# A change to a kernel

A Trainium2 kernel in raw Bass. Each change is traced through the code before it is run; then its result is given, and at the end why.

## The inputs

From the reference program:

~~~python
D_MODEL = 1024
BATCH = 1
SEQ = 256
DEPTH = 4
N_MIXERS = 3
N_A_LAYERS = (DEPTH + 2) // 3
N_B_LAYERS = (DEPTH + 1) // 3
N_C_LAYERS = DEPTH // 3
RMS_EPS = 1e-6
A_EXPAND = 128
A_HEADS = D_MODEL // A_EXPAND
A_HEAD_V = D_MODEL // A_HEADS
A_CHUNK = 64
B_HEAD_DIM = 128
B_HEADS = D_MODEL // B_HEAD_DIM
B_BLOCK = 256
B_TOPK = 3
B_QUERY_BLOCK = 128
REL_BUCKETS = 32
REL_MAX_DISTANCE = 1024
C_WINDOWS = (2, 4, 8, 16)
C_GROUPS = len(C_WINDOWS)
C_GROUP_DIM = D_MODEL // C_GROUPS
D_FF = 4 * D_MODEL
kernel_name = "hybrid_hgrn2_moba_pool_decoder"
_drawn_inputs = setup_inputs
def setup_inputs(seed: int = 0) -> dict:
    key = jax.random.key(seed)
    ks = jax.random.split(key, 16)
    def nrm(k, shape, fan_in):
        return jax.random.normal(k, shape, jnp.float32) * (fan_in ** -0.5)
    def gain(k, shape, s=0.05):
        return 1.0 + s * jax.random.normal(k, shape, jnp.float32)
    return {
        'x': jax.random.normal(ks[0], (BATCH, SEQ, D_MODEL), jnp.float32),
        'norm_mix': gain(ks[1], (DEPTH, D_MODEL)),
        'norm_mlp': gain(ks[2], (DEPTH, D_MODEL)),
        'norm_final': gain(ks[3], (D_MODEL,)),
        'a_w_in': nrm(ks[4], (N_A_LAYERS, D_MODEL, 4 * D_MODEL), D_MODEL),
        'a_lower_bound': jax.random.normal(ks[5], (N_A_LAYERS, A_HEADS * A_EXPAND), jnp.float32),
        'a_head_norm': gain(ks[6], (N_A_LAYERS, A_HEAD_V)),
        'a_w_out': nrm(ks[7], (N_A_LAYERS, D_MODEL, D_MODEL), D_MODEL),
        'b_w_qkv': nrm(ks[8], (N_B_LAYERS, D_MODEL, 3 * D_MODEL), D_MODEL),
        'b_w_out': nrm(ks[9], (N_B_LAYERS, D_MODEL, D_MODEL), D_MODEL),
        'rel_bias': 0.3 * jax.random.normal(ks[10], (REL_BUCKETS, B_HEADS), jnp.float32),
        'c_w_group': nrm(ks[11], (N_C_LAYERS, C_GROUPS, C_GROUP_DIM, C_GROUP_DIM), C_GROUP_DIM),
        'c_scale': gain(ks[12], (N_C_LAYERS, D_MODEL), 0.1),
        'mlp_w1': nrm(ks[13], (DEPTH, D_MODEL, D_FF), D_MODEL),
        'mlp_w2': nrm(ks[14], (DEPTH, D_FF, D_MODEL), D_FF),
    }
def setup_inputs(seed=0):
    import zlib
    import numpy as np
    out = dict(_drawn_inputs(seed))
    spreads = {}
    factors = {'a_lower_bound': 3.053}
    for name, (base, spread) in spreads.items():
        noise = np.random.default_rng([zlib.crc32(name.encode()), seed]).standard_normal(out[name].shape)
        drawn = base * np.exp(spread * noise) if base else spread * noise
        out[name] = __import__('jax').numpy.asarray(drawn.astype(out[name].dtype))
    for name, factor in factors.items():
        out[name] = (out[name] * factor).astype(out[name].dtype)
    return out
~~~

## The kernel

This version passes the check below. Parts that the changes do not touch are left out, as marked.

~~~python
from contextlib import ExitStack
import numpy as np
import concourse.bass as bass
from concourse import mybir
P = 128
ALU = mybir.AluOpType
ACT = mybir.ActivationFunctionType
AX = mybir.AxisListType
F32 = mybir.dt.float32
F32R = mybir.dt.float32r
U8 = mybir.dt.uint8
SEQ, D, DFF, DEPTH, HEADS, BUCKETS = 256, 1024, 4096, 4, 8, 32
KT = D // P
TT = SEQ // P
CH = 512
NCH = DFF // CH
# ... lines 17 to 60 left out
class Chain:
    def __init__(self, eng, sem):
        self.eng, self.own, self.counts, self.last = eng, sem, {}, None
    def did(self, ins, sem=None, value=None):
        key = "own" if sem is None else sem.name
        self.counts[key] = self.counts.get(key, 0) + 1 if value is None else value
        ins.then_inc(self.own if sem is None else sem, 1)
        self.last = (self.own if sem is None else sem, self.counts[key])
    def settle(self):
        if self.last:
            self.eng.wait_ge(*self.last)
def build_decoder(nc, x, norm_mix, norm_mlp, norm_final, a_w_in, a_lower_bound, a_head_norm, a_w_out,
# ... lines 73 to 81 left out
    for layer in range(DEPTH):
# ... lines 83 to 96 left out
    for layer in range(DEPTH):
# ... lines 98 to 104 left out
    with ctx:
        def sb(name, shape, dt=F32):
            return ctx.enter_context(nc.sbuf_tensor(name, shape, dt))
        def sem(name):
            return ctx.enter_context(nc.semaphore(name))
        raw = sb("raw", [P, 2, 2, 2048])
        whi = sb("whi", [P, 2, 2, 2048], F32R)
        wlo = sb("wlo", [P, 2, 2, 2048], F32R)
        xT = sb("xT", [P, KT, SEQ])
        hn = sb("hn", [P, KT, SEQ])
# ... lines 115 to 117 left out
        ident = sb("ident", [P, P])
        ones = sb("ones", [P, P])
# ... lines 120 to 125 left out
        tab = sb("tab", [BUCKETS + 1, HEADS])
# ... lines 127 to 130 left out
        def carve(at, *dims):
            n = int(np.prod(dims))
            v = arena[:, at:at + n]
            names = "abc"[:len(dims)]
            if len(dims) == 1:
                return v
            return v.rearrange(f"p ({' '.join(names)}) -> p {' '.join(names)}", **dict(zip(names[1:], dims[1:])))
        oh = arena_r[:, 0:2048].rearrange("p (a b) -> p a b", a=HEADS)
        ol = arena_r[:, 2048:4096].rearrange("p (a b) -> p a b", a=HEADS)
        scaled = carve(2048, 2, 512)
        act_u = carve(0, 2, 512)
        act_s = carve(1024, 2, 512)
        hh = arena_r[:, 0:2048].rearrange("p (a b c) -> p a b c", a=2, b=4)
        hl = arena_r[:, 2048:4096].rearrange("p (a b c) -> p a b c", a=2, b=4)
        kT = carve(0, HEADS, SEQ)
        qT = carve(2048, HEADS, SEQ)
        v = carve(4096, TT, D)
        lfh = arena_r[:, 0:2048].rearrange("p (a b) -> p a b", a=2)
        lfl = arena_r[:, 2048:4096].rearrange("p (a b) -> p a b", a=2)
        decay_in = carve(6144, 16 * P)
        masks_in = carve(8192, 10, P)
        def by_quad(at):
            return carve(at, 2 * TT * 4 * P).rearrange("p (q t h x) -> p q t h x", q=2, t=TT, h=4)
        kq, qq = by_quad(0), by_quad(2048)
        scratch = [(carve(6144 + 1024 * s, 512), carve(6656 + 1024 * s, 512)) for s in range(2)]
        hn_flat = hn[:, :, :].rearrange("p a b -> p (a b)")
        E = [hn_flat, carve(6144, 2048)]
        pair_ops = [(carve(8192 + 1024 * s, 512), carve(8704 + 1024 * s, 512)) for s in range(2)]
        C0, C1 = carve(10240, D), carve(11264, D)
        att = carve(10240, 4, 3, P)
        cmb = carve(11776, 4, P)
        gate_s = carve(12288, 512)
        gz = [carve(at, 512) for at in (0, 512, 2048, 2560)]
        def halves(flat, at, m, swap):
            if swap:
                at, step = at + 512, m - 512
            else:
                step = m + 512
            return bass.AP(tensor=flat.tensor, offset=flat.offset + at,
                           ap=[list(flat.ap[0]), [2 * m, 256 // m], [step, 2], [1, m]])
        bias = carve(6144, HEADS, SEQ)
        bh = arena_r[:, 0:2048].rearrange("p (a b) -> p a b", a=HEADS)
        bl = arena_r[:, 2048:4096].rearrange("p (a b) -> p a b", a=HEADS)
        probs = carve(8192, 2, 3 * P)
        pT = carve(9216, HEADS, 3 * P)
        flip_in = carve(12416, P)
        bias_row = arena[0:HEADS, 12288:12800]
        gain_rows = arena[0:82, 12288:12288 + P]
        bucket = arena[0:BUCKETS + 1, 4096:4608]
# ... lines 180 to 185 stand in the diff
        lb_a = carve(6144, D)
        hb_pair = ctx.enter_context(nc.psum_tensor("hb", [P, 2, 512], F32))
        hb = [hb_pair[:, i, :] for i in range(2)]
        acc = [ctx.enter_context(nc.psum_tensor(f"acc{i}", [P, 512], F32)) for i in range(4)]
        misc_pair = ctx.enter_context(nc.psum_tensor("misc", [P, 2, 512], F32))
        misc = [misc_pair[:, i, :] for i in range(2)]
        bias_dram = nc.dram_tensor("bias_rows", [HEADS, 2 * SEQ], F32, kind="Internal").ap()
# ... lines 193 to 199 stand in the diff
        low_sb, summed, scaled_done, hh_done, hl_done = (sem("low_sb"), sem("summed"), sem("scaled_done"), sem("hh_done"),
                                                         sem("hl_done"))
        act_chain, dve_chain, pool_chain = sem("act_chain"), sem("dve_chain"), sem("pool_chain")
        const_in, lb_loaded, tab_in, inv_in, x_in, decay_loaded = (sem("const_in"), sem("lb_loaded"), sem("tab_in"), sem("inv_in"), sem("x_in"),
                                    sem("decay_loaded"))
        pool_const, gains_T, gains_sb = sem("pool_const"), sem("gains_T"), sem("gains_sb")
        xT_mm = sem("xT_mm")
        decay_ready = sem("decay_ready")
        gate_act, gate_dve = sem("gate_act"), sem("gate_dve")
        k_tok, kT_mm, kT_sb = sem("k_tok"), sem("kT_mm"), sem("kT_sb")
        lf_ready = sem("lf_ready")
        e_mm, ex_done, p_done, g_mm, g_read, cross_sb = (sem("e_mm"), sem("ex_done"), sem("p_done"),
                                                         sem("g_mm"), sem("g_read"), sem("cross_sb"))
        diag_mm, diag_read, part_done, att_zero = sem("diag_mm"), sem("diag_read"), sem("part_done"), sem("att_zero")
        o_mm, osq_done, oms_mm, ors_done, on_done, oh_done, ol_done = (
            sem("o_mm"), sem("osq_done"), sem("oms_mm"), sem("ors_done"), sem("on_done"), sem("oh_done"),
            sem("ol_done"))
        bias_row_mm, bias_row_sb, bias_out, bias_in, bh_done, bl_done = (
            sem("bias_row_mm"), sem("bias_row_sb"), sem("bias_out"), sem("bias_in"), sem("bh_done"), sem("bl_done"))
        s_mm, smax, sexp, sscaled, p_mm, p_sb = (sem("s_mm"), sem("smax"), sem("sexp"), sem("sscaled"),
                                                 sem("p_mm"), sem("p_sb"))
        silu_done = sem("silu_done")
        band_loaded, yh_done, yl_done, pool_mm = sem("band_loaded"), sem("yh_done"), sem("yl_done"), sem("pool_mm")
        out_mm, out_sb, out_dma = sem("out_mm"), sem("out_sb"), sem("out_dma")
        block = ctx.enter_context(nc.Block())
        def w_k(t, g, kt, lo, hi):
            return t[:, g % 2, kt // 4, kt % 4 * CH + lo:kt % 4 * CH + hi]
        def w_b(t, g, kt, f):
            return t[:, g % 2, kt // 2, kt % 2 * D + f * P:kt % 2 * D + (f + 1) * P]
        def mix_norm(layer):
            return 2 * layer
        def gain_col(n, f):
            if n == 2 * DEPTH:
# ... lines 233 to 236 left out
        def used(g):
            for layer in range(DEPTH):
                for name in ("in", "out", "mlp"):
                    at = first_group.get(f"{name}{layer}")
                    if at is None or g < at:
                        continue
                    k, b = g - at, first_bank[f"{name}{layer}"]
# ... lines 244 to 247 left out
                    elif k == 2 * NCH - 1:
                        found = acc_ready, 4 * (layer + 1), 0
                    elif k > 1 and k % 2 == 0:
                        found = down_done, (NCH - 1) * layer + k // 2, 2
                    else:
                        found = bank_ready, b + 2 * (k if k < 2 else (k + 1) // 2) + 2, 4
            return found
        def o_count(layer):
            return {0: 0, 1: 4, 3: 8}[layer]
        o_banks = [misc[0], misc[1], acc[2], acc[3]]
        ms_banks = [acc[0], acc[1], acc[0], acc[1]]
        out_banks = [hb[0], hb[1], misc[0], misc[1]]
        up_pairs = [hb_pair, misc_pair]
        def ms_bank(n):
            return acc[3] if n % 2 else misc[0]
        after_quarter = [(0,), (1,), (2, 3), (4,), (5,), (6, 7), (8,), (9,), (10, 11), (12,), (13,), (14, 15), (), (), (), ()]
        def wait_level_taken(eng, j, level):
            quad, at = divmod(level, 8)
            if at == 7:
                eng.wait_ge(cross_sb, 2 * j + quad + 1)
            else:
                eng.wait_ge(g_read, 14 * j + 7 * quad + at + 1)
        @block.sync
        def _(sp):
# ... lines 272 to 277 left out
            def load(g, src=None):
                for u in range(2):
                    if g >= 2:
                        sp.wait_ge(lo_done, 2 * (g - 2) + u + 1)
# ... lines 282 to 287 left out
            def w2_src(layer, j):
                return [mlp_w2[layer, j * CH + u * 256:j * CH + (u + 1) * 256, :].rearrange("(k p) n -> p k n", p=P)
                        for u in range(2)]
            for layer in range(DEPTH):
                for g in range(first_group[f"in{layer}"], first_group[f"mlp{layer}"]):
# ... lines 293 to 299 left out
                    if layer == 1 and g == first_group["in1"] + 2:
                        sp.wait_ge(bias_out, 16)
                        sp.dma_start(bias, bass.AP(tensor=bias_dram.tensor, offset=0,
                                                   ap=[[1, P], [2 * SEQ, HEADS], [1, SEQ]])).then_inc(bias_in, 16)
# ... lines 304 to 307 left out
                if layer == 2:
                    sp.wait_ge(x_ready, 4 * (2 * layer + 2))
                    sp.dma_start(lb_in, a_lower_bound.rearrange("(a l) d -> a l d", a=1).to_broadcast([P, 2, D]))\
                        .then_inc(lb_loaded, 16)
                with sp.Fori(0, (NCH - 2) // 2) as it:
                    for c in range(4):
                        g = g0 + 3 + c
                        for u in range(2):
                            j = 2 * it + (2 + c // 2 if c % 2 == 0 else 1 + c // 2)
                            if c % 2 == 0:
                                s = mlp_w1[layer, u * 512:(u + 1) * 512, bass.ds(j * CH, CH)]
                            else:
                                s = mlp_w2[layer, bass.ds(j * CH + u * 256, 256), :]
                            s = s.rearrange("(k p) n -> p k n", p=P)
                            sp.wait_ge(lo_done, 8 * it + (2 * (g - 2) + u + 1))
                            sp.dma_start(raw[:, g % 2, u, :].rearrange("p (k n) -> p k n", n=s.shape[2]), s)\
                                .then_inc(raw_in[g % 2][u], 16)
                load(g0 + 2 * NCH - 1, w2_src(layer, NCH - 1))
                if layer == 0:
                    sp.wait_ge(hl_done, 2 * NCH)
                    sp.dma_start(bucket, c_bucket).then_inc(tab_in, 16)
                    sp.dma_start(tab[0:BUCKETS, :], rel_bias).then_inc(tab_in, 16)
                if layer == 1:
                    sp.wait_ge(hl_done, 2 * NCH * 2)
                    sp.dma_start(inv, c_inv.rearrange("(a g) t -> a g t", a=1).to_broadcast([P, 4, SEQ]))\
                        .then_inc(inv_in, 16)
            for t in range(TT):
                sp.wait_ge(out_sb, 2 * (t + 1))
                sp.dma_start(out[0, t * P:(t + 1) * P, :], x_tok[:, t, :]).then_inc(out_dma, 16)
            sp.wait_ge(out_dma, 16 * TT)
        @block.tensor
        def _(pe):
            def ones_mm(n):
                pe.wait_ge(sum_ready, n + 1)
                if n:
                    pe.wait_ge(rstd_ready, n)
                for i in range(2):
                    mm = pe.matmul(ms_bank(n)[:, 0:SEQ], ones[:, :], hn[:, i, :], start=i == 0, stop=i == 1)
                mm.then_inc(ms_mm, 1)
            def token_column(n):
                pe.wait_ge(rstd_ready, n + 1)
                if n == mix_norm(1):
                    pe.wait_ge(bias_row_sb, 1)
                for t in range(TT):
                    mm = pe.transpose(misc[1][:, t * P:(t + 1) * P], rstd[:, t * P:(t + 1) * P], ident[:, :])
                mm.then_inc(col_mm, 1)
            def norm_steps(n, then=lambda: None):
# ... lines 355 to 360 stand in the diff
                        token_column(n)
                    then()
                return step
            seen = set()
            def need_weights(g, u):
                pe.wait_ge(lo_done, 2 * g + u + 1)
# ... lines 367 to 370 left out
            def mixer_banks(layer, first=0):
                def wait(k):
                    if k >= first + 2:
                        pe.wait_ge(bank_free, free_count(layer) + k - first - 1)
                return wait
            def t_block(g, bank, half, fcol, need, k0=0, k1=KT, x_=(xh, xl)):
                o = bank[:, half * SEQ:(half + 1) * SEQ]
                for kt in range(k0, k1):
# ... lines 379 to 381 left out
                    h, l = (w_k(t, g, kt, fcol * P, (fcol + 1) * P) for t in (whi, wlo))
                    pe.matmul(o, h, x_[0][:, kt, :], start=kt == 0 and half == 0, stop=False,
                              skip_group_check=True)
                    pe.matmul(o, h, x_[1][:, kt, :], start=False, stop=False, skip_group_check=True)
                    mm = pe.matmul(o, l, x_[0][:, kt, :], start=False, stop=kt == KT - 1,
                                   skip_group_check=True)
                return mm
            def w_half(g, bank, t, k0, k1, need):
                for kt in range(k0, k1):
# ... lines 391 to 393 left out
                    h, l = (w_k(x_, g, kt, 0, CH) for x_ in (whi, wlo))
# ... lines 395 to 397 left out
                    mm = pe.matmul(bank[:, :], ls, h, start=False, stop=kt == KT - 1)
                return mm
            def group(kind, g, k, last_read, need, between=lambda: None, banks=hb, x_=(xh, xl),
# ... lines 401 to 415 left out
                for i in range(2):
                    last_read(k + i)
                    for q in range(2):
                        if kind == "T":
                            mm = t_block(g, banks[i], q, 2 * i + q, need, 0, KT, x_)
# ... lines 421 to 425 left out
            def mlp_up(layer, g, lo_at, r_at=None):
                def tile(f, k0, k1):
                    o = out_banks[f]
                    for kt in range(k0, k1):
                        need_x(2 * layer + 1, kt)
                        if f == 0 and kt % 4 == 0:
                            pe.wait_ge(lo_done, lo_at + (kt // 4 + 1))
                        h, l = (w_k(t, g, kt, f * P, (f + 1) * P) for t in (whi, wlo))
                        pe.matmul(o[:, :], h, xhl[:, kt, :, :], start=kt == 0, stop=False, skip_group_check=True)
                        mm = pe.matmul(o[:, 0:SEQ], l, xh[:, kt, :], start=False, stop=kt == KT - 1,
                                       skip_group_check=True)
                    return mm
                if r_at is None:
                    for half in range(2):
                        for f in range(4):
                            if half == 0:
                                pe.wait_ge(x_ready, 4 * (2 * layer + 1) + 1 + f)
                            mm = tile(f, 4 * half, 4 * half + 4)
                            if half and f % 2:
                                mm.then_inc(bank_ready, 1)
                    return
                for i in range(2):
                    pe.wait_ge(summed, r_at + (i - 1))
                    for q in range(2):
# ... lines 450 to 471 stand in the diff
            pe.wait_ge(x_in, 16)
            for f in range(KT):
                for t in range(TT):
                    mm = pe.transpose(acc[f // 2][:, (f % 2 * TT + t) * P:(f % 2 * TT + t + 1) * P],
                                      x_tok[:, t, f * P:(f + 1) * P], ident[:, :])
                if f % 2:
                    mm.then_inc(xT_mm, 1)
            def outputs(weights, p):
                for i in range(2):
                    h = 2 * p + i
                    vt = [v[:, t, h * P:(h + 1) * P] for t in range(TT)]
# ... lines 483 to 487 left out
            for layer in range(DEPTH):
                n = mix_norm(layer)
                g0, b0 = first_group[f"in{layer}"], first_bank[f"in{layer}"]
                need = lambda kt, n=n: need_x(n, kt)
                j = layer // 3
# ... lines 493 to 499 stand in the diff
                        pe.wait_ge(k_tok, 4 * j + 2 * (c // 2) + 2)
                        if c < 2:
                            pe.wait_ge(col_ready, n // 2 + 1)
                        if c >= 2:
                            pe.wait_ge(kT_sb, 4 * j + c - 1)
                        for h in range(2):
                            for t in range(TT):
                                mm = pe.transpose(misc[c % 2][:, (h * TT + t) * P:(h * TT + t + 1) * P],
                                                  v[:, t, (2 * c + h) * P:(2 * c + h + 1) * P], ident[:, :])
                        mm.then_inc(kT_mm, 1)
                    def e_step(i):
# ... lines 511 to 518 left out
                        for k in range(2):
                            h = 4 * (u // 4) + 2 * pair + k
                            o = acc[i % 2][:, k * 256:(k + 1) * 256]
# ... lines 522 to 524 left out
                    def level_product(level):
                        if level >= 2:
                            wait_level_taken(pe, j, level - 2)
                        gb = acc[2 + level % 2]
# ... lines 529 to 534 left out
                    def diagonal_products(quad):
# ... lines 536 to 539 left out
                        for tile in range(TT):
                            gb = acc[tile] if quad else misc[tile]
# ... lines 542 to 545 left out
                    def quad_outputs(quad):
# ... lines 547 to 549 left out
                        for p in (2 * quad, 2 * quad + 1):
                            for i in range(2):
# ... lines 552 to 555 left out
                                mm = pe.matmul(o[:, P:SEQ], v1, att[:, h % 4, 2, :], start=False, stop=True,
                                               skip_group_check=True)
# ... lines 558 to 571 left out
                    def q_steps(quarters=[0]):
                        quarters[0] += 1
                        if quarters[0] == 2:
                            first = 2 if layer == 0 else 0
# ... lines 576 to 603 left out
                    def out_half(k, half):
                        for q in range(2):
                            f = 2 * k + q
                            mm = t_block(go + f // 4, out_banks[k], q, f % 4, need_out, 4 * half, 4 * half + 4, (oh, ol))
# ... lines 608 to 617 left out
                    out_half(1, 0)
                    out_half(2, 0)
                    out_half(3, 0)
                    for k in range(4):
                        out_half(k, 1).then_inc(bank_ready, 1)
                elif layer % 3 == 1:
                    pe.wait_ge(tab_in, 32)
                    pe.wait_ge(pool_const, 6)
                    pe.matmul(misc[1][0:HEADS, :], tab[:, :], bucket, start=True, stop=True).then_inc(bias_row_mm, 1)
                    def s_step(h):
                        s = acc[h % 2]
                        pe.wait_ge(bank_free, free_count(layer) + 4 * (h // 4 + 1))
                        if h == 0:
                            pe.wait_ge(bl_done, 1)
                        if h >= 2:
                            pe.wait_ge(sexp, 2 * (h - 1))
                        pe.matmul(s[:, 0:P], flip[:, :], bh[:, h, P:SEQ], start=True, stop=False)
# ... lines 635 to 637 left out
                        pe.matmul(s[:, P:2 * P], ident_r[:, :], bh[:, h, 0:P], start=True, stop=False,
                                  skip_group_check=True)
                        pe.matmul(s[:, P:2 * P], ident_r[:, :], bl[:, h, 0:P], start=False, stop=False,
                                  skip_group_check=True)
                        pe.matmul(s[:, 2 * P:3 * P], ident_r[:, :], bh[:, h, own], start=False, stop=False,
                                  skip_group_check=True)
                        pe.matmul(s[:, 2 * P:3 * P], ident_r[:, :], bl[:, h, own], start=False, stop=False,
                                  skip_group_check=True)
                        mm = pe.matmul(s[:, P:3 * P], qT[:, h, P:SEQ], kT[:, h, :], start=False, stop=True,
                                       skip_group_check=True)
                        mm.then_inc(s_mm, 1)
                    def p_step(h):
# ... lines 650 to 652 left out
                        for q in range(3):
                            mm = pe.transpose(acc[2 + h % 2][:, q * P:(q + 1) * P], probs[:, h % 2, q * P:(q + 1) * P],
                                              ident[:, :])
                        mm.then_inc(p_mm, 1)
                    quarter = [0]
                    def some_steps():
                        h, odd = divmod(quarter[0], 2)
                        if not odd and 0 <= h - 4 < HEADS:
                            s_step(h - 4)
                        if odd and 0 <= h - 5 < HEADS:
                            p_step(h - 5)
# ... lines 664 to 670 stand in the diff
                        group("TTTTWW"[c], g0 + c, 2 * c, bank_wait, need,
                              some_steps if c else norm_steps(n, some_steps), hb if c else acc[0:2], early=c == 0)
                    while quarter[0] < 2 * (HEADS + 5):
                        some_steps()
                    pe.wait_ge(p_sb, HEADS)
# ... lines 676 to 678 left out
                if layer % 3 == 1:
# ... lines 680 to 685 left out
                            need_o(kt)
                    for c in range(2):
                        group("T", go + c, 2 * c, lambda k: None, need_o_once, banks=out_banks[2 * c:2 * c + 2],
                              x_=(oh, ol))
                elif layer % 3 == 2:
# ... lines 691 to 697 stand in the diff
                                for kt in range(2):
                                    f = 2 * (2 * c + i) + kt
                                    need(f)
                                    at = (2 * i + kt) * SEQ
                                    h, l = (w[:, g0 % 2, c, at:at + SEQ] for w in (whi, wlo))
# ... lines 703 to 709 left out
                    for k in range(4):
                        pe.wait_ge(yl_done, 2 * (k // 2) + 2)
                        for i in range(2):
                            f = 2 * k + i
                            o = out_banks[k][:, i * SEQ:(i + 1) * SEQ]
                            for t in range(TT):
                                for y in (yh, yl):
                                    at = 1024 + k % 2 * 512 + t * SEQ
                                    mm = pe.matmul(o, y[:, t, f * P:(f + 1) * P],
                                                   whi[:, g0 % 2, k // 2, at:at + SEQ],
                                                   start=t == 0 and y is yh, stop=t == 1 and y is yl)
                        mm.then_inc(pool_mm, 1)
                g, b = first_group[f"mlp{layer}"], first_bank[f"mlp{layer}"]
                hl0 = 2 * NCH * layer
                mlp_up(layer, g, 2 * g)
                ones_mm(n + 1)
                mlp_up(layer, g + 1, 2 * (g + 1), hl0 + 2)
                mlp_down(layer, g + 2, 0, 2 * (g + 2), hl0, first=True)
                with pe.Fori(0, (NCH - 2) // 2) as it:
                    for c in range(2):
                        mlp_up(layer, g + 3 + 2 * c, 8 * it + 2 * (g + 3 + 2 * c), 4 * it + (hl0 + 4 + 2 * c))
# ... lines 731 to 736 stand in the diff
                if f == 0:
                    pe.wait_ge(rstd_ready, n)
                mm = pe.matmul(misc[0][:, 0:SEQ], ones[:, :], hn[:, f, :], start=f == 0, stop=f == KT - 1)
            mm.then_inc(ms_mm, 1)
            for t in range(TT):
                for c in range(2):
                    for f in range(4 * c, 4 * c + 4):
                        pe.wait_ge(hn_done, 2 * t + c + 1)
                        mm = pe.transpose(acc[2 * t + c][:, f % 4 * P:(f % 4 + 1) * P],
                                          hn[:, f, t * P:(t + 1) * P], ident[:, :])
                    mm.then_inc(out_mm, 1)
        @block.scalar
        def _(act):
# ... lines 750 to 752 left out
            def split_unit(g, u, it=None, n=2048):
                loads = 16 * (g // 2 + 1)
                act.wait_ge(raw_in[g % 2][u], loads if it is None else 32 * it + loads)
                if g >= 2:
                    signal, at, step = used(g - 2)
                    act.wait_ge(signal, at if it is None else step * it + at)
                act.activation(whi[:, g % 2, u, 0:n], raw[:, g % 2, u, 0:n], ACT.Copy).then_inc(hi_done, 1)
# ... lines 760 to 762 left out
            def take_x(n, between={}):
                for f in range(KT):
                    act.wait_ge(x_ready, 4 * n + f // 2 + 1)
                    if n < 2 * DEPTH:
                        if f == 0 and n == 0:
                            act.wait_ge(gains_sb, 1)
                        act.activation(xh[:, f, :], xT[:, f, :], ACT.Copy, scale=gains[:, gain_col(n, f):gain_col(n, f) + 1])\
                            .then_inc(xh_done, 1)
                    if f in between:
                        between[f]()
                    if f % 4 == 3:
                        fs = slice(f - 3, f + 1)
                        act.activation(hn[:, fs, :], xT[:, fs, :], ACT.Square).then_inc(sq_ready, 1)
            def rms(n):
# ... lines 777 to 779 left out
                ch.did(act.activation(rstd[:, :], ms_bank(n)[:, 0:SEQ], ACT.Ln, scale=1.0 / D, bias=eps_col[:, :]))
                ch.settle()
                act.activation(rstd[:, :], rstd[:, :], ACT.Exp, scale=-0.5).then_inc(rstd_ready, 1)
            take_x(0, {3: lambda: split_unit(0, 0), 5: lambda: split_unit(0, 1)})
# ... lines 784 to 799 left out
            for layer in range(DEPTH):
# ... lines 801 to 807 left out
                if layer % 3 == 0:
# ... lines 809 to 899 left out
                    def o_hi(p):
                        act.wait_ge(on_done, 4 * j + p + 1)
                        act.activation(oh[:, 2 * p:2 * p + 2, :], gz[p].rearrange("p (a b) -> p a b", a=2),
                                       ACT.Copy).then_inc(oh_done, 1)
# ... lines 904 to 963 left out
                elif layer % 3 == 1:
# ... lines 965 to 973 left out
                    def pt_copy(h):
                        act.wait_ge(p_mm, h + 1)
                        act.activation(pT[:, h, :], acc[2 + h % 2][:, 0:3 * P], ACT.Copy).then_inc(p_sb, 1)
                    for k in range(12):
                        if k > 1:
                            split_unit(g0 + 1 + k // 2, k % 2)
                        if k == 2:
                            act.wait_ge(bias_in, 16)
                            act.activation(bh, bias, ACT.Copy).then_inc(bh_done, 1)
# ... lines 983 to 993 left out
                else:
                    act.wait_ge(col_ready, n // 2 + 1)
                    for c in range(2):
                        for t in range(TT):
                            act.wait_ge(bank_ready, b0 + 2 * c + t + 1)
                            act.activation(yh[:, t, c * CH:(c + 1) * CH], acc[2 * c + t][:, :], ACT.Copy,
                                           scale=rcol[:, t:t + 1]).then_inc(yh_done, 1)
                g = first_group[f"mlp{layer}"]
                take_x(n + 1, {} if layer % 3 == 2 else {1: lambda: split_unit(g, 0), 5: lambda: split_unit(g, 1)})
                g, b = first_group[f"mlp{layer}"], first_bank[f"mlp{layer}"]
                r0 = 2 * NCH * layer
                def hidden(par, b_at, r_at, down_at=None, first=False):
                    for i in range(2):
                        act.wait_ge(bank_ready, b_at + (i + 1))
                        if not first:
                            act.wait_ge(hh_done, r_at + (i - 1))
                        act.activation(act_u[:, i, :].rearrange("p (a b) -> p a b", a=2), up_pairs[i][:, :, SEQ:2 * SEQ],
                                       ACT.Copy).then_inc(low_sb, 1)
                        if first and i == 0:
                            rms(n + 1)
                        act.wait_ge(scaled_done, r_at + (i + 1))
                        if not first:
                            act.wait_ge(hl_done, r_at + (i - 1))
                        act.activation(act_s[:, i, :], act_u[:, i, :], ACT.Square)
                        if down_at is not None:
                            act.wait_ge(down_done, down_at)
                        act.activation(hh[:, par, 2 * i:2 * i + 2, :],
# ... lines 1021 to 1023 left out
                hidden(0, b, r0, first=True)
# ... lines 1025 to 1027 left out
                with act.Fori(0, (NCH - 2) // 2) as it:
                    for c in range(2):
                        split(g + 4 + 2 * c, it)
                        hidden(c, 4 * it + (b + 4 + 2 * c), 4 * it + (r0 + 4 + 2 * c),
                               2 * it + ((NCH - 1) * layer + 1 + c))
                        split(g + 5 + 2 * c, it)
                if layer == 2:
                    after_dve()
                    turn(act.activation(lb_in, carve(10240, 2, D), ACT.Exp))
                if g + 2 * NCH < n_groups:
                    if layer == 1:
                        act.wait_ge(band_loaded, 16)
                    split(g + 2 * NCH)
# ... lines 1041 to 1047 stand in the diff
            ch = Chain(dve, dve_chain)
            def split_unit(g, u, it=None, n=2048):
                at = 2 * g + u + 1
                dve.wait_ge(hi_done, at if it is None else 8 * it + at)
                dve.tensor_tensor(wlo[:, g % 2, u, 0:n], raw[:, g % 2, u, 0:n],
                                  whi[:, g % 2, u, 0:n].bitcast(F32), ALU.subtract).then_inc(lo_done, 1)
# ... lines 1054 to 1056 left out
            def take_x(n, update, between={}):
                def lo(f):
                    dve.wait_ge(xh_done, 8 * n + f + 1)
                    ch.did(dve.scalar_tensor_tensor(out=xl[:, f, :], in0=xT[:, f, :],
                                                    scalar=gains[:, gain_col(n, f):gain_col(n, f) + 1],
                                                    in1=xh[:, f, :].bitcast(F32), op0=ALU.mult, op1=ALU.subtract),
# ... lines 1063 to 1076 stand in the diff
                ch.settle()
            dve.wait_ge(pool_const, 6)
            dve.wait_ge(gains_T, 1)
            ch.did(dve.tensor_copy(gains[:, :], misc[1][:, 0:82]), gains_sb)
            ch.settle()
            def start(k):
                dve.wait_ge(xT_mm, k + 1)
                z = acc[k][:, :].rearrange("p (a b) -> p a b", a=2)
                ch.did(dve.tensor_copy(xT[:, 2 * k:2 * k + 2, 0:P], z[:, :, 0:P]))
                ch.did(dve.tensor_copy(xT[:, 2 * k:2 * k + 2, P:SEQ], z[:, :, SEQ - 1:P - 1:-1]), x_ready)
# ... lines 1087 to 1089 left out
            take_x(0, lambda k: None, {2: lambda: split_unit(0, 0), 3: lambda: split_unit(0, 1)})
# ... lines 1091 to 1100 left out
            for layer in range(DEPTH):
                n = mix_norm(layer)
# ... lines 1103 to 1111 left out
                if layer % 3 == 0:
                    def gate_a(c, t):
                        cs = slice(c * CH, (c + 1) * CH)
# ... lines 1115 to 1216 left out
                    def operands(level):
                        quad, lev = divmod(level, 8)
                        e, at = E[level // 2 % 2], 1024 * (level % 2)
# ... lines 1220 to 1313 left out
                    gate_silu_b(3)
                    o_norm(2)
                    o_norm(3)
                    split_unit(out0 + 1, 1)
                    o_lo(2)
                    o_lo(3)
                elif layer % 3 == 1:
                    dve.wait_ge(bias_row_mm, 1)
                    ch.did(dve.tensor_copy(bias_row, misc[1][0:HEADS, :]), bias_row_sb)
                    def row_max(h):
                        dve.wait_ge(s_mm, h + 1)
                        k = 2 * (h % 2)
                        if h >= 2:
                            dve.wait_ge(sexp, 2 * (h - 1))
                            ch.settle()
                        ch.did(dve.tensor_reduce(small[:, k:k + 1], acc[h % 2][:, 0:P], AX.X, ALU.max))
                        ch.did(dve.tensor_reduce(small[:, k + 1:k + 2], acc[h % 2][:, P:3 * P], AX.X, ALU.max))
# ... lines 1331 to 1342 left out
                    def empty(k):
# ... lines 1344 to 1347 left out
                        z = (hb if c else acc)[i][:, :].rearrange("p (a b) -> p a b", a=2)
                        if c >= 4:
                            ins = dve.tensor_scalar(v[:, i, (c - 4) * CH:(c - 3) * CH], hb[i][:, :],
# ... lines 1351 to 1412 left out
                def hidden(par, r_at, first=False):
                    for i in range(2):
# ... lines 1415 to 1418 left out
                        if first and i == 0:
# ... lines 1420 to 1426 left out
                        dve.tensor_tensor(hl[:, par, 2 * i:2 * i + 2, :],
                                          act_s[:, i, :].rearrange("p (a b) -> p a b", a=2),
                                          hh[:, par, 2 * i:2 * i + 2, :].bitcast(F32), ALU.subtract).then_inc(hl_done, 1)
                split(g + 1)
                hidden(0, r0, first=True)
# ... lines 1432 to 1441 left out
                with dve.Fori(0, (NCH - 2) // 2) as it:
# ... lines 1443 to 1449 left out
                if g + 2 * NCH < n_groups:
                    split(g + 2 * NCH)
                if layer == 2:
                    after_act()
                    ch.settle()
# ... lines 1455 to 1462 stand in the diff
                    for f in (2 * k, 2 * k + 1):
                        col = gain_col(2 * DEPTH, f)
                        ch.did(dve.tensor_scalar(x_gained[:, f, :], xT[:, f, :], gains[:, col:col + 1], None, ALU.mult))
                take_x(n + 2, mlp_out, {k: lambda k=k: gained(k) for k in range(4)} if layer == DEPTH - 1 else {})
            dve.wait_ge(rstd_ready, 2 * DEPTH + 1)
            ch.settle()
            for t, own in ((0, slice(0, P)), (1, slice(SEQ - 1, P - 1, -1))):
                for c in range(2):
                    fs = slice(4 * c, 4 * c + 4)
                    r = rstd[:, own].rearrange("p (a b) -> p a b", a=1).to_broadcast([P, 4, P])
                    ch.did(dve.tensor_tensor(hn[:, fs, t * P:(t + 1) * P], x_gained[:, fs, own], r, ALU.mult), hn_done)
            for t in range(TT):
                for c in range(2):
                    dve.wait_ge(out_mm, 2 * t + c + 1)
                    ch.did(dve.tensor_copy(x_tok[:, t, c * CH:(c + 1) * CH], acc[2 * t + c][:, :]), out_sb)
        @block.gpsimd
        def _(pool):
            ch = Chain(pool, pool_chain)
            ch.did(pool.memset(ident[:, :], 0.0))
# ... lines 1482 to 1484 left out
            ch.did(pool.affine_select(out=ident[:, :], in_=ident[:, :], compare_op=ALU.not_equal, fill=1.0, base=0,
                                      pattern=[[-1, P]], channel_multiplier=1), pool_const)
            ch.settle()
            ch.did(pool.memset(ones[:, :], 1.0), pool_const)
# ... lines 1489 to 1491 left out
            ch.did(pool.memset(tab[BUCKETS:BUCKETS + 1, :], MASKED), pool_const)
# ... lines 1493 to 1497 left out
            ch.did(pool.tensor_copy(ident_r[:, :], ident[:, :]), pool_const)
# ... lines 1499 to 1510 left out
            for layer in range(DEPTH):
# ... lines 1512 to 1516 left out
                if layer == 1:
                    pool.wait_ge(bias_row_sb, 1)
                    pool.dma_start(bias_dram, bias_row).then_inc(bias_out, 16)
# ... lines 1520 to 1542 left out
~~~

## The check

Each version is built for the chip and then run in the instruction-level simulator with its race detector on. The run must end, and the outputs must be finite and agree with the reference within bounds. A version can fail by a data race, a semaphore race, a deadlock, NaN or inf, wrong values, a read of memory that it has not written, or a refusal by the build. The simulator fills memory that was never written with NaN and refuses most reads of bytes that still belong to an earlier tile. The race detector takes semaphore waits and drains, with what follows from them, as order. Queue order serves between TensorE's matmuls and transposes, except in the row-tile case below; on another engine it does not order a compute instruction's write after an earlier compute instruction's read, whatever the distance. It also counts as data races, when nothing orders them, two engines on one PSUM bank and 32-partition quadrant, reads included; two matmuls from different row tiles of one tiling mode into one bank and quadrant; and two Pool instructions in which different Q7 cores both read or both write the same 16 partitions, the cores being counted from each operand's start partition. A wait on an engine's compute instruction covers its earlier compute instructions. Most reads of SBUF or PSUM bytes last written under another tensor's name are refused, padding included.

## Change 1, to the kernel above

~~~diff
--- before.py
+++ after.py
@@ -180,6 +180,7 @@
         yh, yl = (w.rearrange("p (t a) b -> p t (a b)", t=TT) for w in (oh, ol))
         inv = carve(4096, 4, SEQ)
         x_tok = carve(0, TT, D)
+        y_tok = carve(0, 4, CH)
         x_gained = carve(4096, KT, SEQ)
         o_r_at = [hn_flat[:, 512 * p:512 * p + 512] for p in range(4)]
         lb_in = carve(4096, 2, D)
@@ -193,7 +194,7 @@
         raw_in = [[sem(f"raw_in{p}{u}") for u in range(2)] for p in range(2)]
         hi_done, lo_done, down_done = sem("hi_done"), sem("lo_done"), sem("down_done")
         bank_ready, bank_free = sem("bank_ready"), sem("bank_free")
-        acc_ready = sem("acc_ready")
+        acc_ready, y_sb, back_mm = sem("acc_ready"), sem("y_sb"), sem("back_mm")
         x_ready, sq_ready, sum_ready, ms_mm = sem("x_ready"), sem("sq_ready"), sem("sum_ready"), sem("ms_mm")
         rstd_ready, hn_done = sem("rstd_ready"), sem("hn_done")
         xh_done, xl_done, col_mm, col_ready = sem("xh_done"), sem("xl_done"), sem("col_mm"), sem("col_ready")
@@ -355,6 +356,8 @@
                 at = [0]
                 def step():
                     at[0] += 1
+                    if at[0] == 1 and n:
+                        back_transposes(n // 2 - 1, 1)
                     if at[0] == 3:
                         ones_mm(n)
                     if at[0] == 4:
@@ -450,22 +453,34 @@
                         mm = tile(2 * i + q, 0, KT)
                     mm.then_inc(bank_ready, 1)
             def mlp_down(layer, g, par, lo_at, hl_at, first=False, last=False):
-                for f in range(KT):
-                    o = acc[f // 2][:, f % 2 * SEQ:(f % 2 + 1) * SEQ]
-                    for kt in range(4):
-                        if f == 0 and kt % 2 == 0:
-                            pe.wait_ge(lo_done, lo_at + (kt // 2 + 1))
-                            pe.wait_ge(hl_done, hl_at + (kt // 2 + 1))
-                        h, l = (w_b(t, g, kt, f) for t in (whi, wlo))
-                        st = first and kt == 0 and f % 2 == 0
-                        pe.matmul(o, h, hh[:, par, kt, :], start=st, stop=False, skip_group_check=True)
-                        pe.matmul(o, h, hl[:, par, kt, :], start=False, stop=False, skip_group_check=True)
-                        mm = pe.matmul(o, l, hh[:, par, kt, :], start=False, stop=last and kt == 3,
-                                       skip_group_check=True)
-                    if last and f % 2:
-                        mm.then_inc(acc_ready, 1)
-                    if not last and f == KT - 1:
-                        mm.then_inc(down_done, 1)
+                for c in range(2):
+                    for t in range(TT):
+                        o = acc[2 * c + t][:, :]
+                        for kt in range(4):
+                            if c == 0 and t == 0 and kt % 2 == 0:
+                                pe.wait_ge(lo_done, lo_at + (kt // 2 + 1))
+                                pe.wait_ge(hl_done, hl_at + (kt // 2 + 1))
+                            at = kt % 2 * D + c * CH
+                            h, l = (w[:, g % 2, kt // 2, at:at + CH] for w in (whi, wlo))
+                            ys, yl = (y[:, par, kt, t * P:(t + 1) * P] for y in (hh, hl))
+                            pe.matmul(o, ys, h, start=first and kt == 0, stop=False, skip_group_check=True)
+                            pe.matmul(o, ys, l, start=False, stop=False, skip_group_check=True)
+                            mm = pe.matmul(o, yl, h, start=False, stop=last and kt == 3, skip_group_check=True)
+                        if last:
+                            mm.then_inc(acc_ready, 1)
+                            if c == 1 and t == 0:
+                                back_transposes(layer, 0)
+                if not last:
+                    mm.then_inc(down_done, 1)
+            def back_transposes(layer, c):
+                pe.wait_ge(y_sb, 4 * layer + 2 * c + 2)
+                for k in (2 * c, 2 * c + 1):
+                    for f in (2 * k, 2 * k + 1):
+                        for t in range(TT):
+                            at = (f % 2 * TT + t) * P
+                            mm = pe.transpose(out_banks[k][:, at:at + P], y_tok[:, 2 * c + t, f % 4 * P:(f % 4 + 1) * P],
+                                              ident[:, :])
+                    mm.then_inc(back_mm, 1)
             pe.wait_ge(pool_const, 2)
             pe.wait_ge(const_in, 16 * 5)
             pe.transpose(misc[1][:, 0:82], gain_rows, ident[0:82, 0:82]).then_inc(gains_T, 1)
@@ -493,7 +508,10 @@
                 if layer % 3 == 0:
                     free = mixer_banks(layer, 4)
                     def acc_read(k):
-                        pe.wait_ge(x_ready, 4 * n + k + 1)
+                        if layer:
+                            pe.wait_ge(y_sb, 4 * (layer - 1) + k + 1)
+                        else:
+                            pe.wait_ge(x_ready, 4 * n + k + 1)
                     group("W", g0, 0, acc_read, need, norm_steps(n), acc[0:2], early=True)
                     group("W", g0 + 1, 2, lambda k: None, need, banks=acc[2:4])
                     def k_transposes(c):
@@ -664,7 +682,7 @@
                         quarter[0] += 1
                     def bank_wait(k):
                         if k < 2:
-                            pe.wait_ge(x_ready, 4 * n + k + 1)
+                            pe.wait_ge(y_sb, 4 * (layer - 1) + k + 1)
                         elif k >= 4:
                             pe.wait_ge(bank_free, free_count(layer) + k - 1)
                     for c in range(6):
@@ -691,7 +709,9 @@
                     for c in range(2):
                         for t in range(TT):
                             if c == 0:
-                                pe.wait_ge(x_ready, 4 * n + t + 1)
+                                pe.wait_ge(y_sb, 4 * (layer - 1) + t + 1)
+                                if t == 1:
+                                    back_transposes(layer - 1, 1)
                             for i in range(2):
                                 o = acc[2 * c + t][:, i * SEQ:(i + 1) * SEQ]
                                 need_weights(g0, c)
@@ -731,6 +751,8 @@
                         mlp_down(layer, g + 4 + 2 * c, (1 + c) % 2, 8 * it + 2 * (g + 4 + 2 * c),
                                  4 * it + (hl0 + 2 * (1 + c)))
                 mlp_down(layer, g + 2 * NCH - 1, 1, 2 * (g + 2 * NCH - 1), hl0 + 2 * NCH - 2, last=True)
+                if layer == DEPTH - 1:
+                    back_transposes(layer, 1)
             n = 2 * DEPTH
             for f in range(KT):
                 pe.wait_ge(sq_ready, 2 * n + f // 4 + 1)
@@ -1041,7 +1063,14 @@
                 if layer == 2:
                     after_dve()
                     turn(act.activation(lb_a, lb_a, ACT.Ln))
-                take_x(n + 2)
+                def y_copy(i):
+                    act.wait_ge(acc_ready, 4 * layer + i + 1)
+                    if i == 0:
+                        act.wait_ge(hl_done, 2 * NCH * (layer + 1))
+                    act.activation(y_tok[:, i, :], acc[i][:, :], ACT.Copy).then_inc(y_sb, 1)
+                for i in range(3):
+                    y_copy(i)
+                take_x(n + 2, {1: lambda: y_copy(3)})
             rms(2 * DEPTH)
         @block.vector
         def _(dve):
@@ -1063,14 +1092,11 @@
                            xl_done)
                 for k in range(4):
                     update(k)
-                    if n < 2 * DEPTH and k:
-                        lo(2 * k - 2)
-                        lo(2 * k - 1)
+                    if n < 2 * DEPTH and k % 2:
+                        for f in range(2 * k - 2, 2 * k + 2):
+                            lo(f)
                     if k in between:
                         between[k]()
-                if n < 2 * DEPTH:
-                    lo(6)
-                    lo(7)
             def column(n):
                 dve.wait_ge(col_mm, n // 2 + 1)
                 ch.did(dve.tensor_copy(rcol[:, :], misc[1][:, 0:SEQ:P]), col_ready)
@@ -1455,8 +1481,8 @@
                     ch.did(dve.tensor_tensor(C0, C0, lb_a, ALU.subtract))
                     turn(dve.tensor_tensor(C1, C1, lb_a, ALU.subtract))
                 def mlp_out(k):
-                    dve.wait_ge(acc_ready, 4 * layer + k + 1)
-                    ch.did(dve.tensor_tensor(xT[:, 2 * k:2 * k + 2, :], acc[k][:, :].rearrange("p (a b) -> p a b", a=2),
+                    dve.wait_ge(back_mm, 4 * layer + k + 1)
+                    ch.did(dve.tensor_tensor(xT[:, 2 * k:2 * k + 2, :], out_banks[k][:, :].rearrange("p (a b) -> p a b", a=2),
                                              xT[:, 2 * k:2 * k + 2, :], ALU.add), x_ready)
                     ch.settle()
                 def gained(k):
~~~

### Trace

**Step 1. Hunks, in order.**
- `y_tok = carve(0, 4, CH)`: new view of arena columns 0..2047.
- Semaphores `y_sb` and `back_mm` are added.
- `norm_steps`: the first step calls `back_transposes(n // 2 - 1, 1)` when n is not 0.
- `mlp_down`: the result is token-major in `acc[2c+t]`. `back_transposes` writes `out_banks` (hb0, hb1, misc0, misc1) from `y_tok`.
- `acc_read`, `bank_wait` and the layer-2 mixer wait on `y_sb`. The layer-2 mixer and the end of the last layer call `back_transposes`.
- ScalarE: four `y_copy` calls, the last inside `take_x`.
- VectorE: the `lo` calls are regrouped in `take_x`, and `mlp_out` reads `out_banks` behind `back_mm`.

**Step 2. The new product.** `ys` is `hh[:, par, kt, t*P:(t+1)*P]`, 128 hidden by 128 tokens, and `h` is 128 by 512. Each output is 128 by 512 fp32, one whole 2 KiB bank. `start=first and kt == 0` falls on the first write of each bank, so one clear serves one group. The weight offset `kt % 2 * D + c * CH` names the same columns as `w_b` with f = 4c..4c+3. The token order of `hh` is that of `xT`, and transposing back keeps it. For k=1 the target is f=2,3, read from `y_tok[:, t, 256:512]`, which is right. The arithmetic holds.

**Step 3. Does `y_tok` overwrite live data?** `act_u` (0..1023) and `act_s` (1024..2047) share its bytes; `hh` is in `arena_r`. `y_copy(0)` waits `hl_done` at 2*NCH*(layer+1). Every VectorE subtraction from `act_s` is then finished, and each of those came behind `hh_done`, so ScalarE's own reads are covered too. The final `x_tok` write on the same bytes comes after `out_mm`, which follows the transposes on PE. This closes.

**Step 4. Do the new waits form a cycle?** Layer 0: `acc_ready` 1 and 2 let `y_copy(0)` and `y_copy(1)` run, so `y_sb` reaches 2. PE, after the third bank, waits `y_sb` at 2, transposes into hb0 and hb1, and raises `back_mm` to 2. `mlp_out(0)` raises `x_ready`, ScalarE passes f=0,1 and reaches `y_copy(3)`, which waits `acc_ready` 4. PE gives that after its last bank, with no further wait. VectorE runs `lo(0..3)` after `update(1)`, before `update(2)` needs `back_mm` 3. The layer-2 mixer needs f=0..3 for t=0 and calls `back_transposes` at t=1, which fits. For layers 1 and 3 the early path of `group` is left out, so where its first step falls is not shown. No cycle stands in the printed lines.

**Step 5. hb0 and hb1.** Their last readers in the MLP are covered by the `hl_done` chain. The next PE write to hb in layer 1 is group c=1, after c=0 has needed x parts that follow `mlp_out(1)`. acc[0] and acc[1] in the next layer are guarded by `y_sb` 1 and 2. acc[2] and acc[3] are guarded by the `y_sb` +4 wait in `back_transposes`. These banks close.

**Step 6. misc1 at the start of layer 1.** Before its groups, PE issues `pe.matmul(misc[1][0:HEADS, :], tab[:, :], bucket, ...).then_inc(bias_row_mm, 1)`. The first `norm_steps` step of group c=0 then runs `back_transposes(0, 1)`, whose k=3 writes all 512 columns of `out_banks[3]`, which is misc1. Is the bias row read in between? Its reader is `dve.tensor_copy(bias_row, misc[1][0:HEADS, :])`, in VectorE's layer-1 body. That follows layer 0's `take_x(n + 2, mlp_out)` on the same queue, and `mlp_out(3)` waits `back_mm` at 4, the very transposes that overwrite misc1. So the copy always finds transposed MLP output in place of the bias. The order is fixed by `back_mm`, so this is no race. It gives finite wrong attention biases, without the masked entries, on every schedule. `token_column` waits `bias_row_sb`, but it comes later and does not protect the row.

**Step 7. misc0 in ordinary layers.** `ones_mm(n)` for even n writes misc0, where `mlp_out(2)` reads. It waits `sum_ready` at n+1. The increment of `sum_ready` is left out, but its matmuls read `hn[:, 0]` and `hn[:, 1]`, sums over all eight squares, and these depend on all four x updates. By the printed names this is ordered.

**Step 8. misc0 after the last layer.** The final norm does not use `ones_mm`. With n=8, PE runs `pe.wait_ge(sq_ready, 2 * n + f // 4 + 1)`, which is 17 for f=0..3, and `rstd_ready` at 8, given by norm 7. Then it runs `pe.matmul(misc[0][:, 0:SEQ], ones[:, :], hn[:, f, :], start=f == 0, ...)`.

`back_transposes(3, 1)` has just filled misc0 and raised `back_mm` to 15, and `mlp_out(2)` reads it as `out_banks[2]`. What does `sq_ready` 17 imply? ScalarE's `take_x(8)` passes f=0,1 at `x_ready` 33, runs `y_copy(3)`, passes f=2,3 at `x_ready` 34, then squares `hn[:, 0:4]`. `x_ready` 34 is raised by `mlp_out(1)`. VectorE must still run `gained(1)` and then `mlp_out(2)`, which raises 35. Nothing in the chain to 17 includes that read.

PE's matmuls for f=0..3 therefore write misc0 with no order against VectorE's read. Only f=4..7 wait `sq_ready` 18, which is after `x_ready` 36. The Trainium skill's PSUM page says a TensorE write and a VectorE read on one bank and quadrant at once raise a collision and give the reader wrong data. Before the change `mlp_out` read acc banks, so misc0 was free here.

**Step 9. Remaining operands.** ScalarE and VectorE read PSUM as fp32, and the transposes take fp32 SBUF input with `ident`; these are legal. `y_tok` is written by `y_copy` before each transpose reads it, so no bytes are read unwritten.

**Step 10. Weighing.** Two faults are found. The lost bias row (step 6) is certain, but shows only when outputs are compared at the end. The unordered misc0 accesses (step 8) hold for every schedule, because no semaphore path joins them, and the race detector should report them during the run, before any comparison. The forecast is a data race on misc0 between the final norm's matmul and `mlp_out(2)`, with wrong values as the second-ranked outcome.

Verdict before the run: it fails with a data race (chance of passing: 2 in 100).

### Result

The version failed with a data race.

~~~text
PsumBankConflict: PSUM bank conflict (core 0): PE WRITE(misc) and the earlier DVE READ(misc) both use PSUM bank 6, partitions 0-31, and nothing orders them: the earlier instruction is DVE instruction #795 and engine PE is only synchronized with DVE instructions through #792.
Prior Instruction I-9453 : DVE TensorTensor wait:S[back_mm]>=15 out=[dt.float32@xT_set+1024:[[2048, 128], [1, 512]]] in=[dt.float32@misc_set:[[1024, 128], [1, 512]], dt.float32@xT_set+1024:[[2048, 128], [1, 512]]] op=AluOpType.add  update:S[x_ready]++1
Current Instruction I-6261 :  PE Matmult wait:S[rstd_ready]>=8 out=[dt.float32@misc_set:[[1024, 128], [1, 256]]] in=[dt.float32@hn_set:[[2048, 128], [1, 256]], dt.float32@ones_set:[[128, 128], [1, 128]]] start_tensor_calc=True stop_tensor_calc=False tile_size=(128, 128) tile_position=(0, 0) 
~~~

## Trying a fix

Step 8 found this: DVE #795, holding `back_mm` 15, is `mlp_out(2)` reading misc0 (bank 6); the unordered PE write is the final-norm matmul after `rstd_ready` 8. PE needs `x_ready` 35. Step 6's overwritten misc1 bias is mended too, through acc[2] after `y_sb` 3.

~~~diff
--- before.py
+++ after.py
@@ -642,5 +642,6 @@
                     pe.wait_ge(tab_in, 32)
                     pe.wait_ge(pool_const, 6)
-                    pe.matmul(misc[1][0:HEADS, :], tab[:, :], bucket, start=True, stop=True).then_inc(bias_row_mm, 1)
+                    pe.wait_ge(y_sb, 4 * (layer - 1) + 3)
+                    pe.matmul(acc[2][0:HEADS, :], tab[:, :], bucket, start=True, stop=True).then_inc(bias_row_mm, 1)
                     def s_step(h):
                         s = acc[h % 2]
@@ -759,4 +760,5 @@
                 if f == 0:
                     pe.wait_ge(rstd_ready, n)
+                    pe.wait_ge(x_ready, 4 * n + 3)
                 mm = pe.matmul(misc[0][:, 0:SEQ], ones[:, :], hn[:, f, :], start=f == 0, stop=f == KT - 1)
             mm.then_inc(ms_mm, 1)
@@ -1346,5 +1348,5 @@
                 elif layer % 3 == 1:
                     dve.wait_ge(bias_row_mm, 1)
-                    ch.did(dve.tensor_copy(bias_row, misc[1][0:HEADS, :]), bias_row_sb)
+                    ch.did(dve.tensor_copy(bias_row, acc[2][0:HEADS, :]), bias_row_sb)
                     def row_max(h):
                         dve.wait_ge(s_mm, h + 1)
~~~

`x_ready` 35 is raised by the conflicting read itself, whose transposes PE has already issued, so the wait adds no cycle. The bias row in acc[2] follows `y_copy(2)`, and `token_column` still waits `bias_row_sb` before `p_step` can reuse that bank. No printed line writes acc[2] between. The remaining risk is a left-out user of acc[2] or a value error that the race hid; a pass is likely. Chance of passing: 87 in 100.

The patched version passed the check.

The run confirms that the wait for `x_ready` 35 and the move to `acc[2]` pass together; neither was run alone, and the patched version was not run on a chip. The patch cures the race: PE now follows the read itself. It gives up the overlap of the final norm's first four matmuls with `mlp_out(2)`. Keeping the sum in `acc[3]`, with `ms_bank(8)` following, would avoid misc0.

## Why change 1 failed

The deciding rule, in the check and the Trainium skill's PSUM page, is that two engines on one bank and quadrant need an order. Before the change `mlp_out` read the acc banks, which kept this matmul clear of it. On a chip the matmul could also overwrite columns 0 to 255 of the data to be added. For the bias row the rule is that a value must be read before its bank is refilled.

The trace in hindsight. The forecast was right. Step 8 decided it, and its ranking above step 6 held, since the race stopped the run before any comparison.

Step 7 rested on the left-out increment of `sum_ready`; the patched version still uses misc0 for the even norms and passes, which settles that doubt. Step 4 left the early path of `group` in layers 1 and 3 unseen; the patched version keeps those calls and ends.

The second fault, that of step 6, is gone in the patched version, where the bias row lies in `acc[2]`, emptied by `y_copy(2)`. Wrong values from that fault alone were not run.

To carry over. When a change makes an engine read its result from a different PSUM bank, follow each later access by another engine to the same bank and quadrant, and check that the waits before it cover that very read, not only an earlier step of the same loop.
